# A change to a kernel

A Trainium2 kernel in Tile for eight cores. Each change is traced through the code before it is run; then its result is given, and at the end why.

## The inputs

From the reference program:

~~~python
D_MODEL = 1024
BATCH = 1
SEQ = 4096
DEPTH = 1
CHUNK = 64
N_MIXERS = 2
N_POOL_LAYERS = (DEPTH + N_MIXERS - 1) // N_MIXERS
N_GLA_LAYERS = DEPTH // N_MIXERS
POOL_WIDTH = D_MODEL
POOL_WINDOWS = (2, 4, 8, 16)
POOL_GROUPS = len(POOL_WINDOWS)
POOL_GROUP_DIM = POOL_WIDTH // POOL_GROUPS
GLA_HEADS = 4
GLA_KEY_WIDTH = D_MODEL // 2
GLA_VALUE_WIDTH = D_MODEL
GLA_HEAD_K = GLA_KEY_WIDTH // GLA_HEADS
GLA_HEAD_V = GLA_VALUE_WIDTH // GLA_HEADS
GLA_GATE_RANK = 16
GLA_GATE_NORMALIZER = 16.0
GLA_IN_WIDTH = 2 * GLA_KEY_WIDTH + 2 * GLA_VALUE_WIDTH + GLA_GATE_RANK
RMS_EPS = 1e-6
kernel_name = "hybrid_pool_gla_streaming_trunk"
_drawn_inputs = setup_float32
def setup_float32(seed: int = 0) -> dict:
    key = jax.random.key(0)
    ks = jax.random.split(key, 16)
    nrm = jax.random.normal
    f32 = jnp.float32
    NP, NG = N_POOL_LAYERS, N_GLA_LAYERS
    return {
        "x": nrm(ks[0], (BATCH, SEQ, D_MODEL), f32),
        "norm_w": 1.0 + 0.02 * nrm(ks[1], (DEPTH, D_MODEL), f32),
        "pool_in_w": nrm(ks[2], (NP, D_MODEL, 2 * POOL_WIDTH), f32) * D_MODEL ** -0.5,
        "pool_group_w": nrm(ks[3], (NP, POOL_GROUPS, POOL_GROUP_DIM, POOL_GROUP_DIM), f32) * POOL_GROUP_DIM ** -0.5,
        "pool_group_b": 0.02 * nrm(ks[4], (NP, POOL_GROUPS, POOL_GROUP_DIM), f32),
        "pool_scale": 1.0 + 0.1 * nrm(ks[5], (NP, POOL_WIDTH), f32),
        "pool_out_w": nrm(ks[6], (NP, POOL_WIDTH, D_MODEL), f32) * POOL_WIDTH ** -0.5,
        "gla_in_w": nrm(ks[7], (NG, D_MODEL, GLA_IN_WIDTH), f32) * D_MODEL ** -0.5,
        "gla_gk_w": nrm(ks[8], (NG, GLA_GATE_RANK, GLA_KEY_WIDTH), f32) * GLA_GATE_RANK ** -0.5,
        "gla_gk_b": 0.02 * nrm(ks[9], (NG, GLA_KEY_WIDTH), f32),
        "gla_head_norm_w": 1.0 + 0.02 * nrm(ks[10], (NG, GLA_HEAD_V), f32),
        "gla_out_w": nrm(ks[11], (NG, GLA_VALUE_WIDTH, D_MODEL), f32) * GLA_VALUE_WIDTH ** -0.5,
        "final_norm_w": 1.0 + 0.02 * nrm(ks[12], (D_MODEL,), f32),
    }
def setup_float32(seed=0):
    import zlib
    import numpy as np
    out = dict(_drawn_inputs(seed))
    spreads = {}
    factors = {'norm_w': 3.958, 'pool_group_b': 5.392, 'final_norm_w': 2.888}
    for name, (base, spread) in spreads.items():
        noise = np.random.default_rng([zlib.crc32(name.encode()), seed]).standard_normal(out[name].shape)
        drawn = base * np.exp(spread * noise) if base else spread * noise
        out[name] = __import__('jax').numpy.asarray(drawn.astype(out[name].dtype))
    for name, factor in factors.items():
        out[name] = (out[name] * factor).astype(out[name].dtype)
    return out
def setup_inputs():
    return {k: jnp.asarray(v).astype(jnp.bfloat16) for k, v in setup_float32(0).items()}
~~~

## The kernel

This version passes the check below.

~~~python
import numpy as np
import concourse.bass as bass
from concourse import masks, mybir
from concourse.libnrt import ArmIdentity
from concourse.replica_groups import get_dma_mask_from_physical
F32 = mybir.dt.float32
BF16 = mybir.dt.bfloat16
ACT = mybir.ActivationFunctionType
ALU = mybir.AluOpType
ENG = mybir.EngineType
WINDOWS = (2, 4, 8, 16)
EPS = 1e-6
HALO = 16
ROWS = 512
D = 1024
N_ARM = 128
LINKS = (0, 3, 1, 2)
ORDER = (6, 7, 4, 5, 2, 3, 0, 1)
def input_shard_spec():
    return {"x": (None, ("core_a", "core_b", "hbm"), None)}
def core_table():
    t = np.zeros((8, 130), np.float32)
    for c in range(8):
        t[c, 0] = 0.0 if c == 0 else 1.0
        for g, w in enumerate(WINDOWS):
            for s in range(16):
                t[c, 1 + g * 16 + s] = w / min(s + 1, w) if c == 0 else 1.0
    t[:, 65:129] = 1.0 - t[:, 1:65]
    t[:, 129] = t[:, 1] - 1.0
    return t
def mask_between(src, dst):
    return get_dma_mask_from_physical(src.rid * 8 + src.pnc, dst.rid * 8 + dst.pnc)
def kernel(tc, ins, outs):
    nc = tc.nc
    xr = ins["x"].rearrange("b (t p) d -> (b t) p d", p=128)
    dst = outs[0].rearrange("b (r t p) d -> t p (b r) d", t=4, p=128)
    in_rows = ins["pool_in_w"].rearrange("n d c -> (n d) c")
    in_w = ins["pool_in_w"].rearrange("n (k p) c -> p (n k) c", p=128)
    out_w = ins["pool_out_w"].rearrange("n (k p) c -> p (n k) c", p=128)
    g_w = ins["pool_group_w"].rearrange("n g (k p) c -> p (n g) k c", p=128)
    table = nc.inline_tensor(core_table(), name="core_table")
    where = {a.logical: a.pa for a in (ArmIdentity(k, n=N_ARM) for k in range(N_ARM))}
    with (
        tc.tile_pool(name="const", bufs=1) as cp,
        tc.tile_pool(name="work", bufs=2) as wp,
        tc.tile_pool(name="small", bufs=6) as sp,
        tc.psum_pool(name="pmm", bufs=8) as pmm,
        tc.manual_schedule(engines={ENG.PE, ENG.Activation, ENG.DVE, ENG.Pool, ENG.SP}),
    ):
        recv = cp.tile([128, 4, 7, D], BF16, name="recv")
        wf = cp.tile([128, 8, D], BF16, name="wf")
        xs = [cp.tile([128, D], BF16, name=f"x{t}") for t in range(4)]
        xh = cp.tile([HALO, D], BF16, name="xh")
        idb = cp.tile([128, 128], BF16, name="idb")
        zero = cp.tile([128, 512], BF16, name="zero")
        wg = cp.tile([128, 8, D], BF16, name="wg")
        wo = cp.tile([128, 8, D], BF16, name="wo")
        hal = wo[:HALO]
        ws = cp.tile([128, D], BF16, name="ws")
        mine = cp.tile([128, D], BF16, name="mine")
        gw = cp.tile([128, 4, 2, 256], BF16, name="gw")
        nwr = cp.tile([8, 128], BF16, name="nwr")
        gbr = cp.tile([16, 128], BF16, name="gbr")
        nw = cp.tile([128, 8], F32, name="nw")
        gbc = cp.tile([128, 16], F32, name="gbc")
        gb, sc = gbc[:, 0:8], gbc[:, 8:16]
        tab = cp.tile([128, 130], F32, name="tab")
        btab = cp.tile([128, 6, 16], F32, name="btab")
        srow = cp.tile([1, D], BF16, name="srow")
        gbs = cp.tile([128, 8], F32, name="gbs")
        fw = cp.tile([128, D], BF16, name="fw")
        fws = cp.tile([128, 512], BF16, name="fws")
        x3s = cp.tile([128, 2, 512], BF16, name="x3s")
        both = cp.tile([128, 64], F32, name="both")
        mhalf = cp.tile([128, 1], F32, name="mhalf")
        hT = cp.tile([128, 8, HALO + ROWS], BF16, name="hT")
        sg = cp.tile([128, 8, ROWS], BF16, name="sg")
        v = cp.tile([128, 8, 2 * HALO + ROWS], BF16, name="v")
        os_ = [cp.tile([128, D], BF16, name=f"o{t}") for t in range(4)]
        with tc.collective(
            replica_groups=[list(range(8))], shared_outs=[recv[:], wf[:], hal], sems=22
        ) as cc:
            nc.vector.memset(zero[:], 0.0)
            ones = sp.tile([1, 128], BF16, name="ones")
            warm = sp.tile([128, 1], BF16, name="warm")
            nc.sync.dma_start(out=xs[0][:], in_=xr[0])
            nc.scalar.dma_start(out=srow[:], in_=ins["pool_scale"][:])
            nc.scalar.activation(warm[:], zero[:, 0:1], ACT.Silu)
            nc.sync.dma_start(out=xs[1][:], in_=xr[1])
            nc.scalar.dma_start(out=nwr[:], in_=ins["norm_w"].rearrange("n (k p) -> (n k) p", p=128))
            nc.sync.dma_start(out=wg[:, :, 0:256], in_=in_w[:, :, D : D + 256])
            nc.sync.dma_start(out=xs[2][:], in_=xr[2])
            nc.sync.dma_start(out=xs[3][128 - HALO :, :], in_=xr[3, 128 - HALO :, :])
            pid = nc.sync.partition_id()
            nc.sync.dma_start(out=ws[:], in_=in_rows[bass.ds(pid * 128, 128), 0:D])
            nc.sync.dma_start(out=gw[:], in_=g_w)
            nc.sync.dma_start(out=wg[:, :, 256:512], in_=in_w[:, :, D + 256 : D + 512])
            nc.sync.dma_start(out=xs[3][: 128 - HALO, :], in_=xr[3, : 128 - HALO, :])
            for a in (512, 768):
                nc.sync.dma_start(out=wg[:, :, a : a + 256], in_=in_w[:, :, D + a : D + a + 256])
            nc.sync.dma_start(out=gbr[0:8, :], in_=ins["pool_group_b"].rearrange("n g (k p) -> (n g k) p", p=128))
            nc.sync.dma_start(out=gbr[8:16, :], in_=ins["pool_scale"].rearrange("n (k p) -> (n k) p", p=128))
            nc.sync.dma_start(out=tab[:], in_=table[bass.ds(pid, 1), :].to_broadcast([128, 130]))
            masks.make_identity(nc, idb[:])
            nc.gpsimd.memset(mhalf[:], -0.5)
            nc.gpsimd.tensor_tensor(both[:], idb[:, 0:64], idb[:, 64:128], ALU.add)
            ppid = nc.gpsimd.partition_id()
            nc.vector.memset(ones[:], 1.0)
            nc.vector.memset(v[:, :, 0 : 2 * HALO], 0.0)
            pw = pmm.tile([128, 512], F32, name="pm")
            def spin(n):
                for _ in range(n):
                    nc.tensor.matmul(pw[:], zero[:, 0:128], zero[:], start=True, stop=True)
            spin(8)
            pv = pmm.tile([128, 512], F32, name="pm")[:].bitcast(BF16).rearrange("p (k n) -> p k n", n=128)
            nc.tensor.transpose(pv[:, 0, 0:8], nwr[:], idb[:8, :8])
            spin(2)
            def divide_scale(banks):
                scb = wp.tile([128, D], F32, name="h")
                for g in range(4):
                    src = banks[g // 2][:, g % 2 * 256 : g % 2 * 256 + 256]
                    nc.scalar.activation(scb[:, g * 256 : (g + 1) * 256], src, ACT.Copy, scale=1.0 / WINDOWS[g])
                return scb
            def bias_table():
                pb = narrow()
                nc.tensor.transpose(pb[:, 0, 0:16], gbr[:], idb[:16, :16])
                nc.vector.tensor_copy(gbc[:], pb[:, 0, 0:16])
                nc.vector.tensor_tensor(gbs[:], gb, sc, ALU.mult)
                for m in range(2, 8):
                    nc.vector.tensor_scalar(
                        btab[:, m - 2], tab[:, 65 + m // 2 * 16 : 81 + m // 2 * 16], gbs[:, m : m + 1], None, ALU.mult
                    )
            def stats(src, n, split):
                ss = sp.tile([128, 2], F32, name="ss")
                ms = sp.tile([128, 1], F32, name="ms")
                junk = wp.tile([128, D], BF16, name="junk")
                if split:
                    junk2 = wp.tile([128, 512], BF16, name="junk2")
                    nc.scalar.activation(
                        junk[:n, 0:512], src[:n, 0:512], ACT.Square, scale=1.0 / 32.0, accum_out=ss[:n, 0:1]
                    )
                    nc.vector.scalar_tensor_tensor(
                        junk2[:n],
                        src[:n, 512:],
                        1.0 / 1024.0,
                        src[:n, 512:],
                        ALU.mult,
                        ALU.mult,
                        accum_out=ss[:n, 1:2],
                    )
                    nc.vector.scalar_tensor_tensor(ms[:n], ss[:n, 0:1], EPS, ss[:n, 1:2], ALU.add, ALU.add)
                else:
                    nc.scalar.activation(junk[:n], src[:n], ACT.Square, scale=1.0 / 32.0, accum_out=ss[:n, 0:1])
                    nc.vector.tensor_scalar(ms[:n], ss[:n, 0:1], EPS, None, ALU.add)
                rs = sp.tile([128, 1], F32, name="rs")
                nc.gpsimd.tensor_tensor(rs[:n], ms[:n], mhalf[:n], ALU.pow)
                return rs
            def normalize(src, rs, n, mask):
                xn = wp.tile([128, D], BF16, name="xn")
                if mask is None:
                    nc.vector.tensor_scalar(xn[:n], src[:n], rs[:n], None, ALU.mult)
                else:
                    nc.vector.tensor_scalar(xn[:n], src[:n], rs[:n], mask[:n], ALU.mult, ALU.mult)
                return xn
            def narrow():
                bank = pmm.tile([128, 512], F32, name="pm")
                return bank[:].bitcast(BF16).rearrange("p (k n) -> p k n", n=128)
            def turn(src, n, other=range(5, 8)):
                parts = (narrow(), narrow())
                for k in range(8):
                    nc.tensor.transpose(parts[k in other][:, k, :n], src[:n, k * 128 : (k + 1) * 128], idb[:n, :n])
                return parts
            def evacuate(pt, n, col, scalar=range(5, 8), vector=((0, 5),)):
                for k in scalar:
                    nc.scalar.activation(
                        hT[:, k, col : col + n], pt[k in scalar][:, k, :n], ACT.Copy, scale=nw[:, k : k + 1]
                    )
                for a, b in vector:
                    nc.vector.tensor_tensor(
                        hT[:, a:b, col : col + n],
                        pt[0][:, a:b, :n],
                        nw[:, a:b].unsqueeze(2).to_broadcast([128, b - a, n]),
                        ALU.mult,
                    )
            def gate(m, c0, n):
                pg = pmm.tile([128, 512], F32, name="pm")
                for k in range(8):
                    nc.tensor.matmul(
                        pg[:, :n],
                        wg[:, k, m * 128 : (m + 1) * 128],
                        hT[:, k, HALO + c0 : HALO + c0 + n],
                        start=k == 0,
                        stop=k == 7,
                    )
                nc.scalar.activation(sg[:, m, c0 : c0 + n], pg[:, :n], ACT.Silu)
            def fold_transpose():
                pt = turn(ws, 128, range(4, 8))
                wsT = wp.tile([128, 8, 128], BF16, name="wsT", bufs=1)
                nc.vector.tensor_copy(wsT[:, 0:4], pt[0][:, 0:4])
                nc.scalar.activation(wsT[:, 4:8], pt[1][:, 4:8], ACT.Copy)
                return wsT
            def fold_multiply(wsT, scb):
                for h in range(2):
                    pf = pmm.tile([128, 512], F32, name="pm")
                    for gg in range(2):
                        g = 2 * h + gg
                        for k in range(2):
                            nc.tensor.matmul(
                                pf[:, gg * 256 : (gg + 1) * 256],
                                wsT[:, 2 * g + k, :],
                                gw[:, g, k, :],
                                start=k == 0,
                                stop=k == 1,
                            )
                    cols = slice(h * 512, (h + 1) * 512)
                    nc.vector.tensor_tensor(mine[:, cols], pf[:], scb[:, cols], ALU.mult)
                inc = cc.remote_dma_broadcast_einops(wf[:], mine[:], remote_sem=cc.sems[1], repeat="R p f -> S p R f")
                cc.wait_inc(cc.sems[1], inc, acquire=[wf[:]])
            def give_halo():
                return cc.remote_dma_broadcast_einops(
                    hal, xs[3][128 - HALO :, :], remote_sem=cc.sems[0], repeat="R p f -> S p R f"
                )
            def take_halo():
                cc.wait_inc(cc.sems[0], halo_inc, acquire=[hal])
                nc.gpsimd.tensor_copy(xh[:].unsqueeze(1), hal[:, bass.ds((ppid + 7) % 8, 1), :])
            def load_rest():
                for a in (4, 0):
                    nc.scalar.dma_start(out=wo[:, a : a + 4, :], in_=out_w[:, a : a + 4, :])
                nc.scalar.dma_start(out=fw[:], in_=ins["final_norm_w"][:].unsqueeze(0).to_broadcast([128, D]))
                for i in range(2):
                    ps, cs = slice(64 * i, 64 * i + 64), slice(512 * i, 512 * i + 512)
                    nc.scalar.dma_start(out=x3s[ps], in_=xr[3, :, cs].rearrange("(s p) c -> p s c", s=2))
                    nc.scalar.dma_start(
                        out=fws[ps], in_=ins["final_norm_w"][cs].unsqueeze(0).to_broadcast([64, 512])
                    )
            sums, ys, zs, waiting, late = [], [], [], [], []
            def flush():
                while waiting:
                    waiting.pop(0)()
            def values(t, part, after=None):
                s0, s1 = t * 128, (t + 1) * 128
                b0 = 2 * HALO + s0
                if part == 0:
                    sums.append(wp.tile([128, 8, HALO + 128], F32, name="su"))
                    ys.append(wp.tile([128, 8, 128], BF16, name="y"))
                    zs.append(wp.tile([128, 8, 128], BF16, name="z"))
                su, y, z = sums[t], ys[t], zs[t]
                for p in range(2 * part, 2 * part + 2):
                    pair = ORDER[2 * p : 2 * p + 2]
                    g, w = pair[0] // 2, WINDOWS[pair[0] // 2]
                    ms = slice(pair[0], pair[1] + 1)
                    e0, e1 = (HALO - w if t == 0 else HALO + s0), HALO + s1
                    c0, c1 = HALO + e0, HALO + e1
                    for m in pair:
                        pv = pmm.tile([128, 512], F32, name="pm")
                        for k in range(8):
                            nc.tensor.matmul(
                                pv[:, : e1 - e0],
                                wf[:, k, m * 128 : (m + 1) * 128],
                                hT[:, k, e0:e1],
                                start=k == 0,
                                stop=k == 7,
                            )
                        nc.scalar.activation(v[:, m, c0:c1], pv[:, : e1 - e0], ACT.Copy)
                        if g:
                            nc.vector.tensor_tensor_scan(
                                su[:, m, HALO - (c1 - c0 - 128) :],
                                v[:, m, c0:c1],
                                v[:, m, c0 - w : c1 - w],
                                gbs[:, m : m + 1] if t == 0 else sums[t - 1][:, m, HALO + 127 : HALO + 128],
                                ALU.add,
                                ALU.subtract,
                            )
                        else:
                            nc.vector.scalar_tensor_tensor(
                                z[:, m, :],
                                v[:, m, b0 - 1 : c1 - 1],
                                gbs[:, m : m + 1],
                                v[:, m, b0:c1],
                                ALU.add,
                                ALU.subtract,
                            )
                        if waiting:
                            waiting.pop(0)()
                    def mix(g=g, w=w, ms=ms, c1=c1):
                        if t == 0 and g:
                            first = su[:, ms, HALO : 2 * HALO]
                            fix = tab[:, 1 + g * 16 : 17 + g * 16].unsqueeze(1).to_broadcast([128, 2, 16])
                            nc.vector.tensor_tensor(first, first, fix, ALU.mult)
                            nc.vector.tensor_tensor(first, first, btab[:, ms.start - 2 : ms.stop - 2], ALU.add)
                        elif t == 0:
                            nc.vector.scalar_tensor_tensor(
                                z[:, ms, 0:1], v[:, ms, b0 : b0 + 1], tab[:, 129:130], z[:, ms, 0:1], ALU.mult, ALU.add
                            )
                        if g:
                            nc.vector.scalar_tensor_tensor(
                                z[:, ms, :], v[:, ms, b0:c1], -float(w), su[:, ms, HALO:], ALU.mult, ALU.add
                            )
                    def product(ms=ms):
                        nc.vector.tensor_tensor(y[:, ms, :], z[:, ms, :], sg[:, ms, s0:s1], ALU.mult)
                    waiting.append(mix)
                    (waiting if t < 3 else late).append(product)
                    if after:
                        after.pop(0)()
            state = {}
            def rstd(t):
                h, hf = state[t]
                junk = wp.tile([128, D], BF16, name="junk")
                ss = sp.tile([128, 2], F32, name="ss")
                ms = sp.tile([128, 1], F32, name="ms")
                rs = sp.tile([128, 1], F32, name="rs")
                for q in range(2):
                    qs = slice(q * 512, (q + 1) * 512)
                    nc.scalar.activation(
                        junk[:, qs], h[:, qs], ACT.Square, scale=1.0 / 32.0, accum_out=ss[:, q : q + 1]
                    )
                nc.gpsimd.tensor_scalar(ms[:], ss[:, 0:1], ss[:, 1:2], EPS, ALU.add, ALU.add)
                nc.gpsimd.tensor_tensor(rs[:], ms[:], mhalf[:], ALU.pow)
                state[t] = hf, rs
            def project(t):
                po = [pmm.tile([128, 512], F32, name="pm") for _ in range(2)]
                h = wp.tile([128, D], F32, name="h")
                hf = wp.tile([128, D], BF16, name="xn")
                for part in (range(6), range(6, 8)):
                    for q in range(2):
                        qs = slice(q * 512, (q + 1) * 512)
                        for i in part:
                            k = ORDER[i]
                            nc.tensor.matmul(po[q][:], ys[t][:, k, :], wo[:, k, qs], start=i == 0, stop=i == 7)
                for q in range(2):
                    qs = slice(q * 512, (q + 1) * 512)
                    nc.vector.tensor_tensor(h[:, qs], po[q][:], xs[t][:, qs], ALU.add)
                    (nc.vector if q else nc.gpsimd).tensor_tensor(hf[:, qs], h[:, qs], fw[:, qs], ALU.mult)
                state[t] = h, hf
                rstd(t)
            def project_last():
                class Part:
                    pass
                def begin(half):
                    a = Part()
                    a.half, a.h, a.hf = half, wp.tile([128, 512], F32, name="h"), wp.tile([128, 512], BF16, name="xn")
                    a.ss = sp.tile([128, 2], F32, name="ss")
                    a.junk = wp.tile([128, 512], BF16, name="junk")
                    return a
                def multiply(a, cs, x_too, meanwhile=None):
                    a.po = pmm.tile([128, 512], F32, name="pm")
                    rows = slice(64 * a.half, 64 * a.half + 64)
                    n = cs.stop - cs.start
                    steps = [(idb[:, rows], xs[3])] * x_too + [(ys[3][:, k, rows], wo[:, k]) for k in ORDER]
                    for i, (lhsT, rhs) in enumerate(steps):
                        for q in range(2):
                            nc.tensor.matmul(
                                a.po[64 * q : 64 * q + 64, :n],
                                lhsT,
                                rhs[:, q * 512 + cs.start : q * 512 + cs.stop],
                                start=i == 0,
                                stop=i == len(steps) - 1,
                            )
                        if i == 3 and meanwhile is not None:
                            meanwhile()
                def absorb(a, cs, i, x_too):
                    src = a.po[:, : cs.stop - cs.start]
                    if not x_too:
                        nc.vector.tensor_tensor(a.h[:, cs], src, x3s[:, a.half, cs], ALU.add)
                        src = a.h[:, cs]
                    nc.scalar.activation(a.junk[:, cs], src, ACT.Square, scale=1.0 / 32.0, accum_out=a.ss[:, i : i + 1])
                    return lambda: nc.vector.tensor_tensor(a.hf[:, cs], src, fws[:, cs], ALU.mult)
                def total(a, count, after):
                    both_sums = pmm.tile([128, 512], F32, name="pm")
                    for q in range(2):
                        for i in range(count):
                            nc.tensor.matmul(
                                both_sums[64 * q : 64 * q + 64, 0:1],
                                both[:],
                                a.ss[:, i : i + 1],
                                start=i == 0,
                                stop=i == count - 1,
                            )
                    ms = sp.tile([128, 1], F32, name="ms")
                    a.rs = sp.tile([128, 1], F32, name="rs")
                    nc.vector.tensor_scalar(ms[:], both_sums[:, 0:1], EPS, None, ALU.add)
                    nc.gpsimd.tensor_tensor(a.rs[:], ms[:], mhalf[:], ALU.pow)
                    after()
                def scale(a):
                    o = os_[3][:, a.half * 512 : a.half * 512 + 512]
                    nc.scalar.activation(o[:, 0:192], a.hf[:, 0:192], ACT.Copy, scale=a.rs[:])
                    nc.vector.tensor_scalar(o[:, 192:], a.hf[:, 192:], a.rs[:], None, ALU.mult)
                    deliver(3 + a.half)
                left, right = slice(0, 256), slice(256, 512)
                a, b = begin(0), begin(1)
                multiply(a, left, False)
                absorb(a, left, 0, False)()
                multiply(a, right, True)
                last = absorb(a, right, 1, True)
                multiply(b, left, True, lambda: total(a, 2, last))
                first = absorb(b, left, 0, True)
                scale(a)
                first()
                multiply(b, right, True)
                last = absorb(b, right, 1, True)
                total(b, 2, last)
                scale(b)
            def finish(t):
                hf, rs = state[t]
                nc.vector.tensor_scalar(os_[t][:], hf[:], rs[:], None, ALU.mult)
                deliver(t)
            def deliver(n):
                t, small = min(n, 3), n >= 3
                part = slice(64 * n - 192, 64 * n - 128) if small else slice(0, 128)
                if small:
                    cols = slice(512 * n - 1536, 512 * n - 1024)
                    parcels = [
                        (os_[3][64 * q : 64 * q + 64, cols], slice(512 * q, 512 * q + 512)) for q in range(2)
                    ]
                else:
                    parcels = [(os_[t][:], slice(0, D))]
                for arm in tc.SwitchCoreId([ENG.Pool, ENG.SP], n=N_ARM):
                    r = arm.logical % 8
                    root = arm.logical - r
                    pa = where[root]
                    spread = {j: mask_between(where[root + j], pa) for j in range(8)}
                    far = {j: LINKS.index((where[root + j].pnc // 2) ^ (pa.pnc // 2)) for j in range(8)}
                    groups = ((0,), (1,), (2,), (3,))
                    pieces = [[j for j in range(1, 8) if far[j] in links] for links in groups]
                    base = 2 + 4 * n
                    if r == 0:
                        if n == 0:
                            cc.wait_entry_barrier(synchronizes=[])
                        if small:
                            nc.sync.dma_start(
                                out=dst[3, part, 0, :].rearrange("p (h c) -> h p c", h=2), in_=os_[3][:, cols]
                            )
                        else:
                            nc.sync.dma_start(out=dst[t, :, 0, :], in_=os_[t][:])
                        for i, ranks in enumerate(pieces):
                            total = sum(bin(spread[j]).count("1") for j in ranks) * len(parcels)
                            cc.wait_inc(cc.sems[base + i], total, acquire=[recv[part, t, j - 1] for j in ranks])
                            a, b = ranks[0], ranks[-1] + 1
                            for c, d in [(a, b)] if b - a == len(ranks) else [(j, j + 1) for j in ranks]:
                                nc.sync.dma_start(out=dst[t, part, c:d, :], in_=recv[part, t, c - 1 : d - 1])
                    else:
                        for i, ranks in enumerate(pieces):
                            if r in ranks:
                                for src, cs in parcels:
                                    cc.remote_dma(
                                        recv[part, t, r - 1, cs],
                                        src,
                                        remote_sem=cc.sems[base + i],
                                        pid=pa.pnc,
                                        routing_id=pa.rid,
                                        dma_engine_mask=spread[r],
                                    )
            rs0 = stats(xs[0], 128, True)
            rs1 = stats(xs[1], 128, True)
            xn0 = normalize(xs[0], rs0, 128, None)
            nc.vector.tensor_copy(nw[:], pv[:, 0, 0:8])
            first = range(4)
            pt0 = turn(xn0, 128, first)
            xn1 = normalize(xs[1], rs1, 128, None)
            evacuate(pt0, 128, HALO, first, ((4, 6), (6, 8)))
            banks = [pmm.tile([128, 512], F32, name="pm") for _ in range(2)]
            for q in range(2):
                nc.tensor.matmul(banks[q][:], ones[:], srow[:, q * 512 : (q + 1) * 512], start=True, stop=True)
            halo_inc = give_halo()
            pt1 = turn(xn1, 128)
            evacuate(pt1, 128, HALO + 128)
            rs2 = stats(xs[2], 128, True)
            for m in range(2):
                gate(m, 0, 128)
            wsT = fold_transpose()
            scb = divide_scale(banks)
            for m in range(2):
                gate(m, 128, 128)
            xn2 = normalize(xs[2], rs2, 128, None)
            fold_multiply(wsT, scb)
            pt2 = turn(xn2, 128)
            evacuate(pt2, 128, HALO + 256)
            take_halo()
            for m in (2, 3):
                gate(m, 0, 256)
            rs3 = stats(xs[3], 128, True)
            rsh = stats(xh, HALO, True)
            for m in range(4):
                gate(m, 256, 128)
            load_rest()
            xn3 = normalize(xs[3], rs3, 128, None)
            xnh = normalize(xh, rsh, HALO, tab[:, 0:1])
            pt3 = turn(xn3, 128)
            evacuate(pt3, 128, HALO + 384)
            pth = turn(xnh, HALO)
            evacuate(pth, HALO, 0)
            for m in (4, 5, 6):
                gate(m, 0, 256)
            bias_table()
            gate(7, 0, 256)
            values(0, 0)
            values(0, 1)
            values(1, 0)
            project(0)
            values(1, 1, [lambda: finish(0)])
            for m in ORDER[0:4]:
                gate(m, 256, 128)
            flush()
            project(1)
            values(2, 0, [lambda: finish(1)])
            values(2, 1)
            for m in ORDER[0:2]:
                gate(m, 384, 128)
            flush()
            project(2)
            values(3, 0, [lambda: finish(2)])
            late[0]()
            values(3, 1)
            flush()
            for p in range(1, 4):
                for m in ORDER[2 * p : 2 * p + 2]:
                    gate(m, 384, 128)
                late[p]()
            project_last()
~~~

## The check

Each version is built for the chip and then run in the instruction-level simulator with its race detector on. The run must end, and the outputs must be finite and agree with the reference within bounds. A version can fail by a data race, a semaphore race, a deadlock, NaN or inf, wrong values, a read of memory that it has not written, or a refusal by the build. The simulator fills memory that was never written with NaN and refuses most reads of bytes that still belong to an earlier tile. Tile gives a tile its slot at its first write; tiles of one tag take their slots in the order in which the code first writes them, while other ready work may be reordered; a deadlock over slots is found when the kernel is built. The race detector takes semaphore waits and drains, with what follows from them, as order. Queue order serves between TensorE's matmuls and transposes, except in the row-tile case below; on another engine it does not order a compute instruction's write after an earlier compute instruction's read, whatever the distance. It also counts as data races, when nothing orders them, two engines on one PSUM bank and 32-partition quadrant, reads included; two matmuls from different row tiles of one tiling mode into one bank and quadrant; and two Pool instructions in which different Q7 cores both read or both write the same 16 partitions, the cores being counted from each operand's start partition. A wait on an engine's compute instruction covers its earlier compute instructions. Most reads of SBUF or PSUM bytes last written under another tensor's name are refused, padding included.

## Change 1, to the kernel above

~~~diff
--- before.py
+++ after.py
@@ -296,8 +296,8 @@
                             nc.vector.scalar_tensor_tensor(
                                 z[:, ms, :], v[:, ms, b0:c1], -float(w), su[:, ms, HALO:], ALU.mult, ALU.add
                             )
-                    def product(ms=ms):
-                        nc.vector.tensor_tensor(y[:, ms, :], z[:, ms, :], sg[:, ms, s0:s1], ALU.mult)
+                    def product(ms=ms, a=0, b=128):
+                        nc.vector.tensor_tensor(y[:, ms, a:b], z[:, ms, a:b], sg[:, ms, s0 + a : s0 + b], ALU.mult)
                     waiting.append(mix)
                     (waiting if t < 3 else late).append(product)
                     if after:
@@ -392,6 +392,10 @@
                 absorb(a, left, 0, False)()
                 multiply(a, right, True)
                 last = absorb(a, right, 1, True)
+                for p in range(2, 4):
+                    for m in ORDER[2 * p : 2 * p + 2]:
+                        gate(m, 448, 64)
+                    late[p](a=64, b=128)
                 multiply(b, left, True, lambda: total(a, 2, last))
                 first = absorb(b, left, 0, True)
                 scale(a)
@@ -504,16 +508,17 @@
             project(1)
             values(2, 0, [lambda: finish(1)])
             values(2, 1)
-            for m in ORDER[0:2]:
+            for m in ORDER[0:4]:
                 gate(m, 384, 128)
             flush()
             project(2)
             values(3, 0, [lambda: finish(2)])
             late[0]()
+            late[1]()
             values(3, 1)
             flush()
-            for p in range(1, 4):
+            for p in range(2, 4):
                 for m in ORDER[2 * p : 2 * p + 2]:
-                    gate(m, 384, 128)
-                late[p]()
+                    gate(m, 384, 64)
+                late[p](a=0, b=64)
             project_last()
~~~

### Trace

1. The hunks, in order.
 - `product` gains the parameters `a=0, b=128`. It now slices `y`, `z` and `sg` by column; the buffers are the same tiles (`y`, `z` of tag `y`/`z`, and `sg`).
 - `project_last` gains, after `last = absorb(a, right, 1, True)`, four `gate(m, 448, 64)` calls (four `pm` tiles) and two calls `late[p](a=64, b=128)`, p = 2, 3.
 - The main line: `ORDER[0:2]` becomes `ORDER[0:4]` for `gate(m, 384, 128)` before `project(2)`. `late[1]()` is added right after `late[0]()`. The last loop runs p = 2, 3 with 64-column gates and `late[p](a=0, b=64)`.

2. Hunk 1: do the defaults leave the old calls unchanged? With a=0, b=128 the slices are `y[:, ms, 0:128]`, `z[:, ms, 0:128]` and `sg[:, ms, s0 : s0 + 128]`, and `s1 = s0 + 128`. The calls through `waiting.pop(0)()` and `late[0]()` pass nothing, so they give the old instruction. `ms=ms` is bound at definition; `s0`, `y`, `z` belong to the one call of `values`. With a=64, b=128 and t=3, `s0 = 384`, so `sg` columns 448:512 are read, inside ROWS = 512.

3. Hunk 2, indices. `gate(m, 448, 64)` reads `hT[:, k, 464:528]`; `hT` has 16 + 512 = 528 columns, so the end is exact. Those columns come from `evacuate(pt3, 128, HALO + 384)`, which writes 400:528 much earlier. It writes `sg[:, m, 448:512]` for m = 2, 3 (p=2) and 0, 1 (p=3). With the 384:448 part written by the last main loop, every column of m = 0..3 is covered once.

4. Hunk 2, does `multiply(a, ...)` read `y` columns not yet written? `begin(0)` gives half 0, `rows = slice(0, 64)`, and `ys[3][:, k, rows]` reads columns 0:64 only. Those are produced by `late[2](a=0, b=64)` and `late[3](a=0, b=64)` for k = 2, 3, 0, 1. `multiply(b, ...)` uses rows 64:128, and the products for 64:128 are issued before `multiply(b, left, ...)`. The column split agrees on both sides.

5. Hunk 2, `pm` slots (8). Are live banks too many? At the added gates, the live bank is the right-half `a.po`, held for the deferred `last` lambda. In order of first write: `a.po` right, four `pg`, `b.po` left, `both_sums`, then `b.po` right. That is the eighth tile from `a.po` right, so it fits even before any release. Each `pg` is freed by its own Silu, which waits on nothing later. The deferred `last` runs in `total`, inside `multiply(b, left, ...)`, before `b.po` right is first written. No cycle forms here.

6. Hunk 3, first part: the hoisted `gate(4, 384, 128)` and `gate(5, 384, 128)`. They write `sg[:, 4, 384:512]` and `sg[:, 5, 384:512]` from `hT` columns 400:528, written before the first `values`. The only reader of these columns is the tile-3 product, issued later. The old loop's p = 1 iteration did the same gates, so nothing is lost or doubled.

7. Hunk 3, second part: `late[1]()` now runs before `values(3, 1)` and before `flush()`. Has the `mix` that fills its `z` slice been issued by then? The queue must be run by hand.
 - Before: `flush()` stands ahead of `project(2)`, and `project` appends nothing, so `waiting` is empty on entry to `values(3, 0, ...)`.
 - Entry with part 0: `zs.append(wp.tile(...))` makes z3. No write to it yet.
 - p = 0: pair (6, 7), g = 3. After m = 6 and m = 7, `if waiting:` is false. Then `waiting.append(mix)` queues mix0 (slice 6:8), and since t = 3, `late.append(product)` makes `late[0]`. `after.pop(0)()` runs `finish(2)`.
 - p = 1: pair (4, 5), g = 2, w = 8. After m = 4, `waiting.pop(0)()` issues mix0, which writes `z[:, 6:8, :]`. After m = 5 `waiting` is empty. Then mix1 (slice 4:6) is queued and `late[1]` made. `after` is now an empty list, so nothing else runs.
 - On return: `waiting = [mix1]`, `late = [product0, product1]`.

8. So `late[0]()` reads `z[:, 6:8, :]`, written by mix0, and is sound. `late[1]()` issues `nc.vector.tensor_tensor(y[:, 4:6, 0:128], z[:, 4:6, 0:128], sg[...], ALU.mult)` while mix1 is still a queued closure. Does anything else write `z[:, 4:6, :]` first? For g = 2 the loop body takes the `if g:` arm, which writes `su` by `tensor_tensor_scan`; the arm that writes `z` directly is the `else`, for g = 0 only. For nonzero g the sole writer is the last statement of `mix`: `z[:, ms, :], v[:, ms, b0:c1], -float(w), su[:, ms, HALO:]`. It is issued in `values(3, 1)`, after m = 2 of p = 2, through `waiting.pop(0)()`. The product therefore precedes its producer in program order.

9. Could the scheduler turn this round? Tile derives dependencies from the order of accesses as written: a read followed by a write of the same bytes becomes write-after-read, so mix1 is held behind the product. `tc.manual_schedule` lists DVE, and both instructions are on `nc.vector`. No legal ordering puts mix1 first.

10. What does the read find? Tag `z` is in `wp` with `bufs=2`, and four z tiles are made, t = 0..3. Tiles z0 and z2 share one slot; z1 and z3 share the other. z3 takes its slot at mix0's write of `z[:, 6:8, :]`, so at `late[1]()` its slices 4:6 hold z1's bytes, last written by tile 1's mix. The check refuses this read of bytes still belonging to an earlier tile, so the finite stale values do not get as far as the comparison.

11. The remaining places: `values(3, 1)` and `flush()` then issue mix1, mix2 and mix3, so `late[2]` and `late[3]` find z slices 2:4 and 0:2 written. In particular, p = 3 is g = 0, whose z comes from the loop body. Operands of the new products are SBUF tensors on VectorE, all starting at partition 0, which raises no quadrant question.

12. Weighing. The column split, the bank count and the hoisted gates all hold. The one fault is `late[1]()` placed before mix1 is drained from `waiting`, and it is certain on every schedule. If the stale read were let through, `y[3][:, 4:6]` would be wrong and the outputs with it, but the refused read comes first. The forecast is a read of bytes that the tile z3 has not yet written and that still belong to z1.

Verdict before the run: it reads memory that it has not written, or goes out of bounds (chance of passing: 3 in 100).

### Result

The version read memory that it had not written, or went out of bounds.

~~~text
concourse.bass_interp.WorkerFailure: Worker process crashed during simulation: 1 (exit code 1), 2 (exit code 1), 3 (exit code 1), 4 (exit code 1), 5 (exit code 1), 6 (exit code 1), 7 (exit code 1), 8 (exit code 1)
Worker 1 raised RuntimeError: Attempt to read data for sbuf tensor z_1525 (id: 103) accessed memory that's potentially conflicting with
- z_619 (line 246, id: 79)
(The other workers' errors are in this exception's `raised`, and on stderr.)
~~~

## Trying a fix

Steps 8 and 10 found this fault: `z_1525` is likely z3 and `z_619`, to which line 246 and id 79 belong, z1. A repair must issue the queued `mix` of slices 4:6 before `late[1]()`; a `flush()` there does so and keeps the early product.

~~~diff
--- before.py
+++ after.py
@@ -515,4 +515,5 @@
             values(3, 0, [lambda: finish(2)])
             late[0]()
+            flush()
             late[1]()
             values(3, 1)
~~~

`flush()` pops the one queued closure, whose `su` and `v` inputs for m = 4, 5 were issued in `values(3, 0)`, so `z[:, 4:6, :]` is written before the product reads it. `values(3, 1)` then starts with an empty queue, which its `if waiting:` allows. No tile is added. What remains is a fault that the first one hid, in the split gates or in the `pm` banks of `project_last`; the counts of step 5 make that unlikely. Chance of passing: 92 in 100.

The patched version passed the check.

The run confirms that the fault is gone and that no second one stops the version in the simulator; it was not run on a chip. The patch cures the fault: the queued `mix` is now issued ahead of its reader. It keeps all of the change and gives up only that the `mix` was issued between the scans of `values(3, 1)`. `flush()` before `late[0]()` would serve too. No run tested the split gates alone.

## Why change 1 failed

The deciding rule is the check's: most reads of bytes that belong to an earlier tile are refused, this product's on VectorE among them, and dependencies follow the order in which the code writes the accesses. Before the change, `late[p]()` for p = 1 stood after `values(3, 1)` and `flush()`, which had emptied `waiting`. A chip would be harmed too: by the code, the product would multiply tile 1's stale values (not run).

The trace in hindsight. Steps 7, 8 and 10 decided it, and they hold. Recounted: eight `pm` tiles from the right-half `a.po` to the right-half `b.po`, `hT` columns 464:528 out of 528, and four z tiles over two slots. The first result settles that the refusal comes before any comparison of values. The patched version keeps the whole change, so the column split, the added gates and the bank count of steps 2 to 6 hold together in the simulator. The trace named no second fault, and none showed.

To carry over. When a deferred consumer is moved earlier among closures drained from a queue, run the queue by hand and check that the producer's closure has already been popped, not merely appended.
